# A change to a kernel

A Trainium2 kernel in raw Bass. Each change is traced through the code before it is run; then its result is given, and at the end why.

## The inputs

From the reference program:

~~~python
D_MODEL = 2048
BATCH = 1
SEQ = 512
DEPTH = 2
N_MIXERS = 2
N_A_LAYERS = (DEPTH + 1) // 2
N_B_LAYERS = DEPTH // 2
EPS = 1e-6
EXPAND = 2
CHUNK = 128
A_WIDTH = EXPAND * D_MODEL
A_GROUPS = 16
A_GROUP_DIM = A_WIDTH // A_GROUPS
B_HEAD_DIM = 128
B_HEADS = D_MODEL // B_HEAD_DIM
B_WIDTH = B_HEADS * B_HEAD_DIM
Q_BLOCK = 128
FORGET_BIAS_MEAN = 3.0
kernel_name = "hybrid_gmlp_fox_interleaved"
_drawn_inputs = setup_inputs
def setup_inputs(seed: int = 0) -> dict:
    key = jax.random.key(seed)
    ks = jax.random.split(key, 13)
    f32 = jnp.float32
    x = jax.random.normal(ks[0], (BATCH, SEQ, D_MODEL), f32)
    a_norm_g = 1.0 + 0.05 * jax.random.normal(ks[1], (N_A_LAYERS, D_MODEL), f32)
    a_w_in = jax.random.normal(ks[2], (N_A_LAYERS, D_MODEL, 3 * A_WIDTH), f32) * D_MODEL ** -0.5
    a_v_norm_g = 1.0 + 0.05 * jax.random.normal(ks[3], (N_A_LAYERS, A_WIDTH), f32)
    a_w_s = jax.random.normal(ks[4], (N_A_LAYERS, A_GROUPS, CHUNK, CHUNK), f32) * CHUNK ** -0.5
    a_b_s = 1.0 + 0.1 * jax.random.normal(ks[5], (N_A_LAYERS, A_GROUPS, CHUNK), f32)
    a_w_out = jax.random.normal(ks[6], (N_A_LAYERS, A_WIDTH, D_MODEL), f32) * A_WIDTH ** -0.5
    b_norm_g = 1.0 + 0.05 * jax.random.normal(ks[7], (N_B_LAYERS, D_MODEL), f32)
    b_w_in = jax.random.normal(ks[8], (N_B_LAYERS, D_MODEL, 4 * B_WIDTH + B_HEADS), f32) * D_MODEL ** -0.5
    b_f_bias = FORGET_BIAS_MEAN + 0.5 * jax.random.normal(ks[9], (N_B_LAYERS, B_HEADS), f32)
    b_q_norm_g = 1.0 + 0.05 * jax.random.normal(ks[10], (N_B_LAYERS, B_HEAD_DIM), f32)
    b_k_norm_g = 1.0 + 0.05 * jax.random.normal(ks[11], (N_B_LAYERS, B_HEAD_DIM), f32)
    b_w_out = jax.random.normal(ks[12], (N_B_LAYERS, B_WIDTH, D_MODEL), f32) * B_WIDTH ** -0.5
    return {"x": x, "a_norm_g": a_norm_g, "a_w_in": a_w_in, "a_v_norm_g": a_v_norm_g,
            "a_w_s": a_w_s, "a_b_s": a_b_s, "a_w_out": a_w_out,
            "b_norm_g": b_norm_g, "b_w_in": b_w_in, "b_f_bias": b_f_bias,
            "b_q_norm_g": b_q_norm_g, "b_k_norm_g": b_k_norm_g, "b_w_out": b_w_out}
def setup_inputs(seed=0):
    import zlib
    import numpy as np
    out = dict(_drawn_inputs(seed))
    spreads = {}
    factors = {'a_v_norm_g': 4.413, 'b_norm_g': 3.763, 'b_q_norm_g': 7.548, 'b_k_norm_g': 8.0}
    for name, (base, spread) in spreads.items():
        noise = np.random.default_rng([zlib.crc32(name.encode()), seed]).standard_normal(out[name].shape)
        drawn = base * np.exp(spread * noise) if base else spread * noise
        out[name] = __import__('jax').numpy.asarray(drawn.astype(out[name].dtype))
    for name, factor in factors.items():
        out[name] = (out[name] * factor).astype(out[name].dtype)
    return out
~~~

## The kernel

This version passes the check below. Parts that the changes do not touch are left out, as marked.

~~~python
from contextlib import ExitStack
import concourse.bass as bass
from concourse import mybir
F32 = mybir.dt.float32
F32R = mybir.dt.float32r
BF16 = mybir.dt.bfloat16
ACT = mybir.ActivationFunctionType
ALU = mybir.AluOpType
AX = mybir.AxisListType
ds = bass.ds
P = 128
EPS = 1e-6
def build_trunk(nc, x, a_norm_g, a_w_in, a_v_norm_g, a_w_s, a_b_s, a_w_out,
                b_norm_g, b_w_in, b_f_bias, b_q_norm_g, b_k_norm_g, b_w_out, out):
    SEQ, D = x.shape[1], x.shape[2]
    NT = SEQ // P
# ... lines 17 to 22 left out
    FB = 512
    HF = SEQ // 2
    NF = D // FB
    KP = KC // 2
    KY = AW // P
    VU = AW // (2 * FB)
    ZU = AW // FB
    NU = VU + ZU
# ... lines 31 to 35 left out
    STEPS = NU * 2 * KP
    B0 = NF * KY
    UB = NU
    KIND = ["qk", "vz", "qk", "vz", "qk", "vz", "vz", "qk"]
# ... lines 40 to 42 left out
    NB_U = len(KIND)
    NUT = UB + NB_U
    HG = 4
# ... lines 46 to 66 left out
    with ExitStack() as ctx:
        base = (nc.sbuf_base + 31) // 32 * 32
        def at(name, offset, shape, dt=F32):
            return nc.alloc_sbuf_tensor_at(name, shape, dt, offset=base + offset)
# ... lines 71 to 78 left out
        raw = at("raw", 114688, [P, 4, 4, FB])
# ... lines 80 to 83 left out
        eU = at("eU", 188416, [P, 2, FB])
        cA = at("cA", 192512, [P, 2, FB])
        zs = at("zs", 180224, [P, 2, 6, HF])
        stage = at("stage", 192512, [P, 3, NT, 2 * P])
        y0 = at("y0", 196608, [P, NT, FB])
        vg_row = at("vg_row", 196608, [P, 2, FB])
        junk_v = at("junk_v", 200704, [P, FB])
        ws_raw = at("ws_raw", 202752, [P, 4, P])
        t2 = at("t2", 204800, [P, 2, FB])
        yhl = at("yhl", 0, [P, KY - 4, 2, SEQ], F32R)
        ytail = at("ytail", 180224, [P, 4, 2, SEQ], F32R)
        w_raw = at("w_raw", 114688, [P, R, FB])
        w_hi = at("w_hi", 147456, [P, R, FB], F32R)
        w_lo = at("w_lo", 163840, [P, R, FB], F32R)
        acc = [at(f"acc{f}", (122880, 131072, 139264, 196608)[f], [P, NT, FB]) for f in range(NF)]
        junk_b = at("junk_b", 192512, [P, 2, FB])
# ... lines 100 to 105 stand in the diff
        f_rows = at("f_rows", 196608, [P, 4, SEQ])
        wf_0, wf_1 = (wf_raw[:, :].rearrange("p (k e h) -> p k e h", e=2, h=H)[:, :, e:e + 1, :] for e in range(2))
        wf_parts = [(wf_0, 1.0), (wf_1, 1.0), (wf_0, -1.0), (wf_sum[:, :, :, :], 1.0)]
        rstd_row, f_lin, f_min, f_abs = (f_rows[0:H, i, :] for i in range(4))
        f_log, f_one, cum_T = rstd_row, f_lin, f_abs
        qkT = at("qkT", 0, [P, HG, 2, SEQ])
        qkT_12 = at("qkT_12", 147456, [P, 2, 2, SEQ])
        qkT_14 = at("qkT_14", 163840, [P, 2, 2, SEQ])
        vz = at("vz", 16384, [P, 2, 2, NT, 2 * HD])
        NBK = NT * (NT + 1) // 2
        probs = at("probs", 32768, [P, 2, NBK * P])
        probs_T = at("probs_T", 43008, [P, 2, NBK * P])
        y_s = at("y_s", 53248, [P, 3, 2, SEQ], F32R)
        y_s3 = at("y_s3", 122880, [P, 2, SEQ], F32R)
        accb = [at(f"accb{f}", (65536, 90112, 74752, 99328)[f], [P, NT, FB]) for f in range(NF)]
        cum_row = at("cum_row", 196608, [P, 2, SEQ])
# ... lines 122 to 152 left out
        hrstd = small("hrstd", [P, NT])
# ... lines 154 to 167 left out
        ps = [ctx.enter_context(nc.psum_tensor(f"ps{i}", [P, 4, 512], F32)) for i in range(2)]
        pP, pX, pY, pR = ps[0][:, 0:2, :], ps[0][:, 2:4, :], ps[1][:, 0:2, :], ps[1][:, 2:4, :]
        pR_c = pR.rearrange("p b (c d) -> p (b c) d", d=GD)
        raw_loaded = [sem(f"raw_loaded{s}") for s in range(4)]
        rawb_loaded = [sem(f"rawb_loaded{s}") for s in range(3)]
# ... lines 173 to 176 left out
        lo1_ready = sem("lo1_ready")
# ... lines 178 to 244 left out
        lo_ready = sem("lo_ready")
# ... lines 246 to 259 left out
        qkT_psum = sem("qkT_psum")
        qkT_out = sem("qkT_out")
        qkT_stored = [sem("qkT_stored0"), sem("qkT_stored1")]
        v_b = sem("v_b")
        tanh_b = sem("tanh_b")
        z_b = sem("z_b")
# ... lines 266 to 290 left out
        lastT_ready = sem("lastT_ready")
        attended = sem("attended")
        yb_ready = sem("yb_ready")
        yT_psum = sem("yT_psum")
        yh_ready = sem("yh_ready")
        yl_ready = sem("yl_ready")
        tile2_used = sem("tile2_used")
        half_done = sem("half_done")
        half_added = sem("half_added")
        out_stored = sem("out_stored")
        block = ctx.enter_context(nc.Block())
        def step_of(u, ph, k):
            return (u * 2 + ph) * KP + k
        def first(u):
            return u == 0 or u == UB
        def halves_before(u):
# ... lines 307 to 318 stand in the diff
            own = u >= UB and KIND[u - UB] == "vz"
            return [(e1v if own else e1, c11_ready, 0, 1), (cA, c21_ready, 2, 1),
                    (eU, c12_ready, 0, 0), (e57v if own else e57, c22_ready, 2, 0)]
        buffers = products_of(0)
        def turns_before(u):
            return 4 * sum(KIND[b] == "vz" and KIND[b - 1] == "qk" for b in range(1, u - UB))
        def stores_before(u):
            return 4 * sum(KIND[b - 1] == "vz" for b in range(1, u - UB))
        def bank_of(h):
            if h % 2 or h == 0:
                pair, n = pR, (h + 1) // 2
            else:
                pair, n = pY, h // 2 - 1
            return pair[:, n % 2, :], pair[:, 1 - n % 2, :]
        def before(h):
            return h - 2 if h >= 3 else h - 1 if h == 1 else None
# ... lines 335 to 344 left out
        def _(sp):
            def load_x(n):
                c = n % KP
                if 3 <= n:
                    sp.wait_ge(x_turned, min(n - 2, KP))
                if n >= KP:
                    sp.wait_ge(sq_ready, (n - KP + 1) * NT)
                sp.dma_start(stage[:, n % 3, :, :], x_t[:, :, c * 2 * P:(c + 1) * 2 * P]).then_inc(x_loaded[n % 3], 16)
            def weights(u, row):
                if u < VU:
                    return a_v[row:row + P, u, :, :]
                if u < NU:
                    return a_uz[row:row + P, :, (u - VU) * FB:(u - VU + 1) * FB]
                g0, g1 = HALVES[u - UB]
                c = (0 if KIND[u - UB] == "qk" else 2 * D) + g0 * FB
                apart = D + (g1 - g0) * FB
                o = max(0, c + 2 * apart - 4 * D)
                return b_w_in[0][row:row + P, c - o:c - o + 2 * apart].rearrange("r (s c) -> r s c", s=2)[:, :, o:o + FB]
            def load_step(u, ph, k):
# ... lines 364 to 370 stand in the diff
                    sp.wait_ge(x_turned, KP + 2 * f + 2)
                    sp.wait_ge(sqb_ready, NT * (f + 1))
                elif g >= 4:
                    sp.wait_ge(lo1_ready, g - 3)
                k1, k2 = weights(u, 2 * k * P), weights(u, (2 * k + 1) * P)
                if ph == 0:
                    sp.dma_start(slot[:, 1:3, :], k1).then_inc(loaded, 16)
                    if first(u):
                        sp.dma_start(slot[:, 0, :], k2[:, 0, :]).then_inc(loaded, 16)
                    else:
                        sp.dma_start(slot[:, 0:4:3, :], k2).then_inc(loaded, 16)
                else:
                    q = u * KP + k
                    sp.dma_start(slot[:, 0:4:3, :], k2).then_inc(loaded, 16)
                    sp.wait_ge(t2_stored[q % 2], (q // 2 + 1) * 16)
                    sp.dma_start(slot[:, 2, :], t2_dram[k, :, :]).then_inc(loaded, 16)
            def load_y(k):
                if k < 2:
                    sp.wait_ge(t2_stored[k], VU * KP * 8 + ZU * KP * 8)
                    if k == 0:
                        for s in range(2):
                            sp.wait_ge(yA_stored[s], (ZU - 2) * 16)
                else:
                    sp.wait_ge(yAl_ready, k - 1)
                if k == KY - 8:
                    for s in range(2):
                        sp.wait_ge(yA_stored[s], (ZU - 1) * 16)
                sp.dma_start(t2[:, k % 2, :], yT_dram[k, :, :]).then_inc(y_loaded[k % 2], 16)
            def load(i):
                f, k = i // KY, K_ORDER[i // KY][i % KY]
                if i >= R:
                    sp.wait_ge(lo_ready, i - R + 1)
                sp.dma_start(w_raw[:, i % R, :], a_out[k * P:(k + 1) * P, f * FB:(f + 1) * FB])\
                    .then_inc(w_loaded[i % R], 16)
            def load2(i):
                p, f, k = i // (2 * NF), i // 2 % NF, i % 2
                row = (2 * p + k) * HD
                if i >= R:
                    sp.wait_ge(lo_ready, B0 + i - R + 1)
                sp.dma_start(w2_raw[:, i % R, :], b_out[row:row + HD, f * FB:(f + 1) * FB])\
                    .then_inc(w_loaded[i % R], 16)
            def load_acc(f):
                sp.wait_ge(step_done, step_of(NUT - 1, 1, f // 2 * 3 + 3))
                sp.dma_start(accb[f][:, :, :], x2_dram[f, :, :, :]).then_inc(accb_loaded[f], 16)
# ... lines 415 to 433 left out
            sp.wait_ge(lo1_ready, STEPS - 3)
# ... lines 435 to 437 left out
            for i in range(R, B0):
                f, k = i // KY, i % KY
                load(i)
                if f == 0 and k + 3 < KY - 4:
                    load_y(k + 3)
                if f == 0 and 12 <= k < 24:
                    if k == 12:
                        sp.wait_ge(lo1_ready, STEPS)
                    t, c = (k - 12) % NT, (k - 12) // NT
                    sp.dma_start(acc[c][:, t, :], x_t[:, t, c * FB:(c + 1) * FB]).then_inc(acc_loaded, 16)
                elif f == 1 and k < NT:
                    if k == 0:
                        sp.wait_ge(yA_psum, 2 * ZU)
                    sp.dma_start(acc[3][:, k, :], x_t[:, k, 3 * FB:4 * FB]).then_inc(acc3_loaded, 16)
                elif f == NF - 1 and k in (24, 26, 28):
                    load_step(UB, 0, (k - 24) // 2)
            for u in range(UB, NUT):
                for ph in range(2):
# ... lines 456 to 462 stand in the diff
            load_acc(1)
            for i in range(R, 2 * NF * NP):
                load2(i)
                if i == R or i == R + 2:
                    load_acc(2 + (i - R) // 2)
            for f in range(NF):
                for th in range(2):
                    sp.wait_ge(half_added, (NP - 1) * 2 * NF + 2 * f + th + 1)
                    sp.dma_start(out_t[:, 2 * th:2 * th + 2, f * FB:(f + 1) * FB],
                                 accb[f][:, 2 * th:2 * th + 2, :]).then_inc(out_stored, 16)
            sp.wait_ge(out_stored, 16 * 2 * NF)
        @block.gpsimd
        def _(pool):
            pool.memset(ident[:, :], 0.0).then_inc(const_ready, 1)
            pool.memset(ident_b[:, :], 0.0).then_inc(const_ready, 1)
            pool.memset(mask_b[:, :], 0.0).then_inc(const_ready, 1)
# ... lines 479 to 489 left out
            for i in range(VU):
# ... lines 491 to 501 left out
                for b, (buf, done, t0, n1) in enumerate(buffers):
                    g0 = i * 4 + n1 * 2
                    pool.wait_ge(v_gained, 4 * i + b + 1)
                    for t in range(2):
                        pool.dma_start(v_dram[g0:g0 + 2, :, t0 + t, :].rearrange("g p d -> p g d"),
                                       buf[:, t, :].rearrange("p (g d) -> p g d", g=2)).then_inc(v_stored, 16)
# ... lines 508 to 520 left out
            for j in range(ZU):
# ... lines 522 to 525 left out
                for e, buf in enumerate((cA, eU)):
                    pool.dma_start(buf[:, :, :].rearrange("p s (c d) -> p (s c d)", d=GD),
                                   v_dram[2 * j + e, :, :, :].rearrange("p c d -> p (c d)")).then_inc(v_loaded[e], 16)
                if j < ZU - 1:
                    for e, buf in enumerate((cA, y0[:, 0:2, :])):
                        pool.wait_ge(yA_out, 2 * j + e + 1)
                        pool.dma_start(yT_dram[4 * j + 2 * e:4 * j + 2 * e + 2, :, :].rearrange("k p t -> p k t"),
                                       buf if e else buf[:, :, :]).then_inc(yA_stored[e], 16)
# ... lines 534 to 563 left out
            def first_loads(i):
                if i == 0:
                    for s in range(2):
                        pool.wait_ge(qkT_stored[s], 16 * (H - HG))
# ... lines 568 to 572 left out
                elif i == 6:
                    pool.wait_ge(cum_stored, 16)
                    pool.wait_ge(own_stored, 16 * stores_before(NUT))
                    load_cum(0)
                    load_cum(1)
            def store_products(u):
                if u == NUT - 2:
                    pool.wait_ge(vz_stored, 16 * stores_before(u + 1))
                    pool.wait_ge(own_stored, 16 * stores_before(u + 1))
                (gv, gz), n = HALVES[u - UB], stores_before(u + 1) // 2
                z0, z1, v0, v1 = products_of(u)
                pieces = [(v0, 0, v_b, 1), (v1, 0, v_b, 2), (v1, 1, v_b, 2), (z0, 0, z_b, 1), (z0, 1, z_b, 2),
                          (v0, 1, v_b, 2), (z1, 0, z_b, 2), (z1, 1, z_b, 2)]
                for i, ((buf, _, t0, _), t, ready, count) in enumerate(pieces):
                    pool.wait_ge(ready, n + count)
                    if u + 2 < NUT:
                        pool.wait_ge(step_done, step_of(u + 1, 0, 0) + i + 2)
                    else:
# ... lines 591 to 596 stand in the diff
                    if u == NUT - 2:
                        first_loads(i)
            for u in range(UB + 1, NUT):
                b = u - UB
                if KIND[b - 1] == "vz":
                    store_products(u - 1)
                elif KIND[b] == "vz":
                    qk_power(turns_before(u) // 4)
                    for r in range(HG):
                        h = turns_before(u) + r
                        pool.wait_ge(qkT_out, h + 1)
                        for n, g in enumerate(HALVES[b - 1]):
                            pool.dma_start(qkT_dram[HG * g + r, :, n, :], stg[:, r % 2, n, :])\
                                .then_inc(qkT_stored[r % 2], 16)
                if b == 2:
                    pool.wait_ge(cumT_ready, 1)
                    pool.dma_start(cum_dram, cum_T).then_inc(cum_stored, 16)
            pool.wait_ge(step_done, step_of(NUT - 1, 1, 2))
            load_qkT(2)
            pool.wait_ge(step_done, step_of(NUT - 1, 1, 3))
            load_qkT(3)
            pool.wait_ge(step_done, step_of(NUT - 1, 1, 4))
            load_vz(1)
            pool.wait_ge(vz_stored, 16 * stores_before(NUT))
# ... lines 621 to 633 left out
        def _(act):
# ... lines 635 to 639 left out
            def high(u, ph, k):
                g, n = step_of(u, ph, k), width_of(u, ph)
                act.wait_ge(t_ready, g + 1)
                if g == STEPS:
                    act.wait_ge(step_done, STEPS)
                elif g == STEPS + 1:
                    act.wait_ge(tile_used, B0)
# ... lines 647 to 657 left out
            def x_leave(k):
# ... lines 659 to 662 left out
                if k == KP:
                    act.wait_ge(tile_used, B0 - KY + 4)
                c, gain = k % KP, a_gain if k < KP else b_gain
                turned = pX if KP <= k < 2 * KP - 2 else pR
                for e in range(2):
                    ins = act.activation(zs[:, k % 2, 2 + e:5 + e:2, :],
                                         turned[:, e, :].rearrange("p (h t) -> p h t", h=2),
                                         ACT.Copy, scale=gain[:, 2 * c + e:2 * c + e + 1])
                ins.then_inc(z_ready, 1)
            def x_high1(k):
                c = k % KP
                act.wait_ge(z_ready, k + 1)
                if k >= KP:
                    act.wait_ge(tile_used, B0 - KY + 10 + 2 * c + 1)
# ... lines 677 to 680 left out
            def x_high2(k):
# ... lines 682 to 684 left out
                if k >= KP:
                    act.wait_ge(tile_used, B0)
# ... lines 687 to 693 left out
                    act.wait_ge(x1_ready, KP)
                    act.wait_ge(s4_ready, KP)
                else:
                    act.wait_ge(sq_ready, i * NT)
                for t in range(NT):
                    act.activation(junk_x[:, t, :], stage[:, n % 3, t, :], ACT.Square,
                                   accum_out=ssx8[:, t, c:c + 1]).then_inc(sq_ready, 1)
            def middle_leave(u):
                (p1, *_), _, _, (p57, *_) = products_of(u)
                act.wait_ge(m1_done, u + 1)
                if first(u):
                    act.wait_ge(x1_ready, KP if u == 0 else 2 * KP)
                    act.wait_ge(s4_ready, KP if u == 0 else 2 * KP)
                elif u <= VU:
                    act.wait_ge(v_stored, u * 128)
                elif u < NU:
# ... lines 710 to 715 stand in the diff
                    act.wait_ge(own_stored, 16 * stores_before(u + 1))
                    act.wait_ge(cum_stored, 16)
                act.activation(p1[:, :, :], pP, ACT.Copy).then_inc(e1_ready, 1)
                act.wait_ge(m7_done, u + 1)
                act.activation(p57[:, :, :], pX, ACT.Copy).then_inc(e7_ready, 1)
            def end_leave(u):
                act.wait_ge(m6_done, u + 1)
                if u == 0:
                    act.wait_ge(sq_ready, KP * NT)
                if u > UB:
                    act.wait_ge(qkT_psum, turns_before(u + 1))
                    if stores_before(u + 1):
                        act.wait_ge(vz_stored, 16 * stores_before(u + 1))
                act.activation(eU[:, :, :], pP, ACT.Copy).then_inc(eU_ready, 1)
            def v_gate(i, b):
                buf, done, t0, n1 = buffers[b]
# ... lines 732 to 734 left out
                for t in range(2):
                    act.activation(buf[:, t, :], buf[:, t, :], ACT.Gelu_apprx_tanh,
                                   scale=rstd_a[:, t0 + t:t0 + t + 1]).then_inc(v_gelu, 1)
                for t in range(2):
# ... lines 739 to 741 left out
                    act.activation(junk_v[:, :], buf[:, t, :], ACT.Square,
                                   accum_out=vsq[:, t0 + t, 2 * i + n1:2 * i + n1 + 1]).then_inc(vsq_ready, 1)
            def z_gate(j, h):
                z, z_done, t0, _ = buffers[h]
# ... lines 746 to 754 left out
                for t in range(2):
                    ins = act.activation(y0[:, t0 + t, :], z[:, t, :], ACT.Tanh, scale=hrstd_a[:, t0 + t:t0 + t + 1])
                ins.then_inc(tanh_ready, 1)
                act.wait_ge(m_done, VU + j + 1)
                for t in range(2):
                    ins = act.activation(m[:, t, :], m[:, t, :], ACT.Gelu_apprx_tanh,
                                         scale=rstd_a[:, t0 + t:t0 + t + 1])
                ins.then_inc(gelu_ready, 1)
            def v_scale(j, e):
                buf = (cA, eU)[e]
# ... lines 765 to 767 left out
                m = buf[:, :, :].rearrange("p s (c d) -> p (s c) d", d=GD)
                for c in range(NT):
                    ins = act.activation(m[:, c, :], m[:, c, :], ACT.Copy, scale=vrstd[:, c:c + 1])
                ins.then_inc(v_scaled, 1)
# ... lines 772 to 774 left out
            def y_high(k):
                act.wait_ge(y_loaded[k % 2], (k // 2 + 1) * 16)
                if k == 0:
                    act.wait_ge(step_done, STEPS - KP)
                elif k == KC:
                    act.wait_ge(step_done, STEPS)
# ... lines 781 to 843 left out
            def x_square_b(f, t):
# ... lines 845 to 849 left out
                if n == 0:
                    act.wait_ge(tile_used, B0 - KY + 4)
# ... lines 852 to 855 left out
            act.wait_ge(step_done, STEPS - 1)
# ... lines 857 to 860 left out
            for f in range(NF):
                for k in range(KY):
                    if f * KY + k + LEAD < B0:
# ... lines 864 to 895 left out
                elif k < 7:
                    x_square_b(NF - 1, k - 3)
            middle_leave(UB)
            x_high2(KP + 1)
            x_high2(KP + 2)
            for k in range(1, KP):
                high(UB, 1, k)
                if k + 2 < KP:
                    x_high2(KP + k + 2)
            def qk_square(n, u, i):
                buf, done, t0, _ = products_of(u)[i]
                c = 4 * n + QK_ORDER.index(i)
                act.wait_ge(done, u + 1)
                if c == 0:
                    act.wait_ge(rstd_ready, 1)
                if c >= 2:
# ... lines 912 to 919 stand in the diff
                for t in range(2):
                    ins = act.activation(stg[:, c % 2, t, :], buf[:, t, :], ACT.Square,
                                         scale=rstd[:, t0 + t, :])
                ins.then_inc(qk_squares, 1)
            def qk_turned(h):
                act.wait_ge(qkT_psum, h + 1)
                if h % HG < 2:
                    act.wait_ge(qkss_ready, h // HG * 4 + 4)
                if h >= 2:
                    act.wait_ge(qkT_stored[h % 2], 32 * (h // 2))
                if h == 0:
                    act.wait_ge(gain_ready, 1)
                act.activation(stg[:, h % 2, 0, :], pR[:, 0, :], ACT.Copy)
                act.activation(stg[:, h % 2, 1, :], pR[:, 1, :], ACT.Copy, scale=gk_col).then_inc(qkT_out, 1)
            def v_scale_b(u, i):
                buf, done, t0, _ = products_of(u)[2 + i]
                act.wait_ge(done, u + 1)
                for t in range(2):
                    ins = act.activation(buf[:, t, :], buf[:, t, :], ACT.Copy, scale=rstd[:, t0 + t, :])
                ins.then_inc(v_b, 1)
            def z_tanh(u, i):
                buf, done, t0, _ = products_of(u)[i]
                n = stores_before(u + 1) // 4
                act.wait_ge(done, u + 1)
# ... lines 944 to 954 stand in the diff
                    act.wait_ge(consts_loaded, 112)
                elif n == 3:
                    act.wait_ge(wf_sum_low, 1)
                w, sign = wf_parts[n]
                act.activation(wf_hl[:, n, :, 0:2 * H].rearrange("p k (d h) -> p k d h", d=2),
                               w.broadcast_to([P, KP, 2, H]), ACT.Copy, scale=sign).then_inc(wf_hi_ready, 1)
            def forget_exp():
                act.wait_ge(f_step, 4)
                act.activation(f_abs, f_lin, ACT.Abs, bias=fb_col[0:H, :]).then_inc(f_act, 1)
                act.wait_ge(f_act, 1)
                act.activation(f_abs, f_abs, ACT.Exp, scale=-1.0).then_inc(f_act, 1)
            def forget_log():
                act.wait_ge(f_act, 2)
                act.activation(f_abs, f_abs, ACT.Ln, bias=1.0).then_inc(f_act, 1)
            def exps(h):
                s = side_of(h)
                for n, i in enumerate(Q_ROWS[0:3]):
                    p = probs[:, s, row_at[i]:row_at[i] + (i + 1) * P]
                    act.wait_ge(logits, 3 * h + n + 1)
                    act.activation(p, p, ACT.Exp, scale=-1.0, bias=nmin[:, s, i:i + 1],
                                   accum_out=rsum[:, s, i:i + 1]).then_inc(probs_ready, 1)
            def last_exp(h):
# ... lines 977 to 979 left out
                act.activation(p, p, ACT.Exp, scale=-1.0, bias=nmin[:, s, 1:2],
                               accum_out=rsum[:, s, 1:2]).then_inc(last_probs, 1)
            def probs_turned(h):
                one, two = bank_of(h)
                act.wait_ge(probsT_psum, h + 1)
                for b, bank in enumerate((one, two)):
                    ins = act.activation(probs_T[:, side_of(h), b * 4 * P:(b + 1) * 4 * P], bank, ACT.Copy)
                ins.then_inc(probsT_ready, 1)
# ... lines 988 to 998 left out
            for u in range(UB + 1, NUT):
                b = u - UB
                turns = KIND[b] == "vz" and KIND[b - 1] == "qk"
                for ph in range(2):
                    for k in range(KP):
                        high(u, ph, k)
                        if ph == 0:
                            store_t2(u, k)
                            if k == 0:
                                end_leave(u - 1)
                                if u - 1 > UB and KIND[b - 2] == "qk" and KIND[b - 1] == "vz":
                                    qk_turned(turns_before(u) - 1)
# ... lines 1011 to 1018 left out
                            elif k <= 4:
                                if b == 3 and k == 1:
                                    forget_log()
                                qk_square(turns_before(u) // 4, u - 1, QK_ORDER[k - 1])
                        else:
                            if k == 0:
                                middle_leave(u)
                            if turns and 5 <= k:
                                qk_turned(turns_before(u) + k - 5)
# ... lines 1028 to 1031 left out
                            if u == NUT - 1:
# ... lines 1033 to 1047 left out
            def split2(i):
                act.wait_ge(w_loaded[i % R], (B0 + i) // R * 16 + 16)
                if i >= R:
                    act.wait_ge(tile2_used, i - R + 1)
                elif i == 0:
                    act.wait_ge(step_done, step_of(NUT - 1, 1, KP - 1))
                act.activation(w2_hi[:, i % R, :], w2_raw[:, i % R, :], ACT.Copy).then_inc(hi_ready, 1)
            def own_turned(r):
                h = H - HG + r
                act.wait_ge(qkT_psum, h + 1)
                act.activation(qkT_of(h)[:, 0, :], pX[:, 0, :], ACT.Copy)
                act.activation(qkT_of(h)[:, 1, :], pX[:, 1, :], ACT.Copy, scale=gk_col).then_inc(qkT_out, 1)
# ... lines 1060 to 1062 left out
            end_leave(NUT - 1)
            split2(2)
            split2(3)
            for p in range(1, NP + 1):
                e, o, m = 2 * p, 2 * p + 1, 2 * NF * (p - 1)
                for i in range(2 * NF):
# ... lines 1069 to 1078 left out
                    if p == 1 and 2 <= i < 6:
                        qk_square(NP // 2 - 1, NUT - 1, QK_ORDER[i - 2])
# ... lines 1081 to 1094 left out
        def _(pe):
# ... lines 1096 to 1107 left out
            def wait_pR(u):
# ... lines 1109 to 1114 left out
                elif u > UB and turns_before(u) > turns_before(u - 1):
                    pe.wait_ge(qkT_out, turns_before(u))
                else:
                    pe.wait_ge(c11_ready, u)
            def first_half(u, k):
                g, one, end = step_of(u, 0, k), k == 0, k == KP - 1
                pe.wait_ge(lo1_ready, g + 1)
# ... lines 1122 to 1155 left out
            def second_half(u, k):
                last = u == NUT - 1
                g, one, end = step_of(u, 1, k), k == 0, k == KP - 1
                pe.wait_ge(lo1_ready, g + 1)
# ... lines 1160 to 1248 left out
            def tile(i, S, hi, lo, start, stop):
                s = i % R
                pe.wait_ge(lo_ready, i + 1)
# ... lines 1252 to 1296 left out
            def turn_head(h, u, dst):
# ... lines 1298 to 1303 left out
                mm.then_inc(qkT_psum, 1)
# ... lines 1305 to 1329 left out
            def score(h):
# ... lines 1331 to 1335 left out
                if h == 0:
                    pe.wait_ge(c11_ready, NUT)
                elif h == 2:
                    pe.wait_ge(c12_ready, NUT)
# ... lines 1340 to 1417 left out
            for u in range(UB + 1, NUT):
# ... lines 1419 to 1421 left out
                for k in range(KP):
                    second_half(u, k)
                    if KIND[b] == "vz" and KIND[b - 1] == "qk" and 3 <= k < 7:
                        h = turns_before(u) + k - 3
# ... lines 1426 to 1436 left out
            def half_block(p, f, th):
                m = (p * NF + f) * 2 + th
                if m == 0:
                    pe.wait_ge(eU_ready, NUT)
                elif m == 1:
                    pe.wait_ge(c21_ready, NUT)
# ... lines 1443 to 1447 left out
                for k in range(2):
                    n = (p * NF + f) * 2 + k
                    pe.wait_ge(lo_ready, B0 + n + 1)
# ... lines 1451 to 1483 left out
            for p in range(1, NP + 1):
                for i in range(2 * NF):
                    if p < NP:
                        heads(p, i - (p == 1))
                    if i == 0 and 3 <= p < 7:
# ... lines 1489 to 1491 left out
                        turn_head(h, NUT - 1, pX)
                    half_block(p - 1, i // 2, i % 2)
        @block.vector
        def _(dve):
            def sums(u, ph, k):
                g = step_of(u, ph, k)
                m = raw_of(g)
                dve.wait_ge(*raw_wait(g))
                if ph == 0:
                    dve.tensor_tensor(m[:, 0:2, :], m[:, 0:2, :], m[:, 1:3, :], ALU.add).then_inc(t_ready, 1)
                else:
                    dve.tensor_tensor(m[:, 1, :], m[:, 3, :], m[:, 2, :], ALU.add).then_inc(t_ready, 1)
            def sum_t2(u, k):
                g, q = step_of(u, 0, k), u * KP + k
# ... lines 1506 to 1508 left out
                dve.tensor_tensor(t2[:, q % 2, :], raw_of(g)[:, 0, :], raw_of(g)[:, 2, :], ALU.add)\
                    .then_inc(t2_ready, 1)
            def low_halves(u):
                g = step_of(u, 0, 0)
                for i, (done, count) in enumerate(((hi1_half, halves_before(u) + 1), (hi1_ready, g + 1))):
                    r = slice(2 * i, 2 * i + 2)
                    dve.wait_ge(done, count)
                    ins = dve.tensor_tensor(u_lo[:, u_of(g), r, :], raw_of(g)[:, r, :],
                                            u_hi[:, u_of(g), r, :].bitcast(F32), ALU.subtract)
                ins.then_inc(lo1_ready, 1)
            def low(u, ph, k):
                g, n = step_of(u, ph, k), width_of(u, ph)
                dve.wait_ge(hi1_ready, g + 1)
                dve.tensor_tensor(u_lo[:, u_of(g), 0:n, :], raw_of(g)[:, 0:n, :],
                                  u_hi[:, u_of(g), 0:n, :].bitcast(F32), ALU.subtract).then_inc(lo1_ready, 1)
            def x_sums(k):
# ... lines 1525 to 1529 left out
                dve.scalar_tensor_tensor(z2[:, c, 0, :], z[:, 0, :], -1.0, z[:, 5, :], ALU.mult, ALU.subtract)\
                    .then_inc(s2_ready, 1)
                dve.wait_ge(s2_ready, k + 1)
                dve.scalar_tensor_tensor(z2[:, c, 1, :], z[:, 3, :], -1.0, z2[:, c, 0, :], ALU.mult, ALU.subtract)\
                    .then_inc(s4_ready, 1)
                dve.wait_ge(x1h_ready, k + 1)
                if k >= KP:
                    dve.wait_ge(tile_used, B0 - KY + 12 + 2 * min(c, KP - 3))
# ... lines 1538 to 1546 left out
            def x_stats_a():
                dve.wait_ge(sq_ready, KP * NT)
                dve.tensor_reduce(msx_a[:, 0, :], ssx8[:, :, :], AX.X, ALU.add).then_inc(means_ready, 1)
                dve.wait_ge(means_ready, 1)
                dve.tensor_scalar(msx_a[:, 1, :], msx_a[:, 0, :], 1.0 / D, EPS, ALU.mult, ALU.add)\
                    .then_inc(means_ready, 1)
                dve.wait_ge(rstda_ready, 1)
                dve.tensor_scalar(hrstd_a[:, :], rstd_a[:, :], 0.5, None, ALU.mult).then_inc(hrstda_ready, 1)
            def sum_57(u):
                e = products_of(u)[3][0]
                dve.wait_ge(e7_ready, u + 1)
                if first(u):
                    dve.wait_ge(step_done, step_of(u, 1, 0))
                else:
                    dve.wait_ge(m5_done, u if u < UB else u - 1)
                dve.tensor_tensor(e[:, :, :], e[:, :, :], pY, ALU.add).then_inc(e57_ready, 1)
            def sum_11(u):
                e = products_of(u)[0][0]
                dve.wait_ge(e1_ready, u + 1)
                dve.wait_ge(step_done, step_of(u + 1, 0, 0) if first(u) else step_of(u, 1, 0))
                dve.tensor_tensor(e[:, :, :], e[:, :, :], pR, ALU.add).then_inc(c11_ready, 1)
            def sums_end(u):
# ... lines 1569 to 1577 left out
                dve.tensor_tensor(cA[:, :, :], eU[:, :, :], pX, ALU.add).then_inc(c21_ready, 1)
                dve.wait_ge(e57_ready, u + 1)
                dve.scalar_tensor_tensor(e[:, :, :], e[:, :, :], -1.0, eU[:, :, :], ALU.mult, ALU.subtract)\
# ... lines 1581 to 1583 left out
                else:
                    dve.wait_ge(step_done, step_of(u + 1, 0, 0))
                dve.scalar_tensor_tensor(eU[:, :, :], eU[:, :, :], -1.0, pY, ALU.mult, ALU.subtract)\
                    .then_inc(c12_ready, 1)
            def v_gain(i, b):
                buf, _, t0, n1 = buffers[b]
                dve.wait_ge(vg_loaded, i * 16 + 16)
                dve.wait_ge(vsq_ready, (4 * i + b + 1) * 2)
                dve.tensor_tensor(buf[:, :, :], buf[:, :, :], vg_row[:, n1:n1 + 1, :].broadcast_to([P, 2, FB]), ALU.mult)\
                    .then_inc(v_gained, 1)
            def v_stats():
                dve.tensor_reduce(vms[:, 0, :], vsq[:, :, :], AX.X, ALU.add).then_inc(means_ready, 1)
                dve.wait_ge(means_ready, 3)
                dve.tensor_scalar(vms[:, 1, :], vms[:, 0, :], 1.0 / AW, EPS, ALU.mult, ALU.add).then_inc(means_ready, 1)
            def z_silu(j, h):
                t0 = 2 * h
                dve.wait_ge(tanh_ready, 2 * j + h + 1)
                dve.scalar_tensor_tensor(y0[:, t0:t0 + 2, :], y0[:, t0:t0 + 2, :], 1.0, buffers[h][0][:, :, :],
                                         ALU.add, ALU.mult).then_inc(silu_ready, 1)
            def z_times_u(j, h):
                t0 = 2 * h
                dve.wait_ge(silu_ready, 2 * j + h + 1)
                dve.wait_ge(gelu_ready, 2 * j + h + 1)
                for t in range(2):
                    ins = dve.scalar_tensor_tensor(y0[:, t0 + t, :], y0[:, t0 + t, :], hrstd_a[:, t0 + t:t0 + t + 1],
                                                   buffers[2 + h][0][:, t, :], ALU.mult, ALU.mult)
                if h == 1:
                    ins.then_inc(y0_ready, 1)
            def mix_leave(j, e):
# ... lines 1613 to 1617 left out
                dve.scalar_tensor_tensor(m, pR_c, bs_col[:, g:g + 1], m, ALU.add, ALU.mult).then_inc(y_ready, 1)
# ... lines 1619 to 1696 left out
            def split(i):
                dve.wait_ge(hi_ready, i + 1)
                dve.tensor_tensor(w_lo[:, i % R, :], w_raw[:, i % R, :], w_hi[:, i % R, :].bitcast(F32),
                                  ALU.subtract).then_inc(lo_ready, 1)
            def add_out(f):
# ... lines 1702 to 1706 left out
                for b in range(2):
                    o = acc[f][:, 2 * b:2 * b + 2, :]
                    ins = dve.tensor_tensor(o, ps[f % 2][:, 2 * b:2 * b + 2, :], o, ALU.add)
                    if f == NF - 1:
                        ins.then_inc(sum3_out, 1)
                if f < NF - 1:
                    ins.then_inc(sum_out, 1)
            def x_means():
                dve.wait_ge(sqb_ready, NF * NT)
                dve.tensor_reduce(msx[:, 0, :], ssx[:, :, :], AX.X, ALU.add).then_inc(means_ready, 1)
                dve.wait_ge(means_ready, 5)
                dve.tensor_scalar(msx[:, 1, :], msx[:, 0, :], 1.0 / D, EPS, ALU.mult, ALU.add).then_inc(means_ready, 1)
                dve.wait_ge(consts_loaded, 96)
                dve.scalar_tensor_tensor(gk_col, qg_col, -SCALE, kg_col, ALU.mult, ALU.mult).then_inc(gain_ready, 1)
            dve.wait_ge(step_done, STEPS - 1)
# ... lines 1722 to 1724 left out
            for f in range(NF):
                for k in range(KY):
                    if f * KY + k + LEAD < B0:
# ... lines 1728 to 1767 left out
            for k in range(KP):
# ... lines 1769 to 1780 left out
                elif k == 6:
                    dve.wait_ge(rstd_ready, 1)
                    dve.tensor_scalar(hrstd[:, :], rstd[:, :, 0], 0.5, None, ALU.mult).then_inc(hrstd_ready, 1)
            sum_t2(UB + 1, 0)
            def qk_sum(n, u, i):
                c = 4 * n + QK_ORDER.index(i)
                dve.wait_ge(qk_squares, c + 1)
                dve.tensor_reduce(qkss[:, i, :, :],
                                  stg[:, c % 2, :, :].rearrange("p t (h d) -> p t h d", d=HD), AX.X, ALU.add)\
                    .then_inc(qkss_ready, 1)
            def qk_mean(n, i):
                dve.wait_ge(qkss_ready, 4 * n + QK_ORDER.index(i) + 1)
                dve.tensor_scalar(qkms[:, i, :], qkss[:, i, :, :].rearrange("p t h -> p (t h)"), 1.0 / HD, EPS,
                                  ALU.mult, ALU.add).then_inc(qkms_ready, 1)
            def qk_norm(n, u, i):
                buf, _, t0, _ = products_of(u)[i]
                c = 4 * n + QK_ORDER.index(i) + 1
                dve.wait_ge(qkr_ready, c)
                r = qkr[:, i, :, :, 0]
                dve.tensor_tensor(r, r, rstd[:, t0:t0 + 2, :].broadcast_to([P, 2, HG]), ALU.mult).then_inc(qkr_scaled, 1)
                dve.wait_ge(qkr_scaled, c)
                m = buf[:, :, :].rearrange("p t (h d) -> p (t h) d", d=HD)
                for t in range(2):
                    ins = dve.tensor_tensor(m[:, t * HG:(t + 1) * HG, :], m[:, t * HG:(t + 1) * HG, :],
                                            qkr[:, i, t, :, :].broadcast_to([P, HG, HD]), ALU.mult)
                ins.then_inc(qk_normed, 1)
            def z_half(u, i):
# ... lines 1808 to 1814 stand in the diff
                dve.tensor_tensor(wf_sum[:, :, :, :], wf_0, wf_1, ALU.add).then_inc(wf_sum_low, 1)
            def wf_low(n):
                w, sign = wf_parts[n]
                dve.wait_ge(wf_hi_ready, n + 1)
                if n == 3:
                    dve.wait_ge(wf_sum_low, 1)
                dve.scalar_tensor_tensor(wf_hl[:, n, :, 2 * H:3 * H], w[:, :, 0, :], sign,
                                         wf_hl[:, n, :, 0:H].bitcast(F32), ALU.mult, ALU.subtract).then_inc(wf_sum_low, 1)
            def forget_rows():
                dve.wait_ge(own_stored, 64)
                dve.wait_ge(rstdT_psum, 1)
                dve.tensor_copy(rstd_row, pR[0:H, 1, :]).then_inc(f_step, 1)
            def forget_leave():
                dve.wait_ge(f_psum, 1)
                dve.wait_ge(f_step, 1)
                dve.tensor_copy(f_abs, pR[2 * H:3 * H, 0, :]).then_inc(f_step, 1)
                dve.wait_ge(f_step, 2)
                dve.tensor_tensor(f_lin, pR[0:H, 0, :], f_abs, ALU.add).then_inc(f_step, 1)
                dve.wait_ge(f_step, 3)
                dve.tensor_tensor(f_lin, f_lin, rstd_row, ALU.mult).then_inc(f_step, 1)
                dve.wait_ge(f_step, 4)
                dve.tensor_scalar(f_min, f_lin, fb_col[0:H, :], 0.0, ALU.add, ALU.min).then_inc(f_step, 1)
            def forget_sums():
# ... lines 1838 to 1842 left out
                dve.tensor_tensor_scan(cum_T, f_one, f_log, 0.0, ALU.mult, ALU.add).then_inc(cumT_ready, 1)
            def row_logits(h):
# ... lines 1845 to 1847 left out
                for n, i, bank, c in ((1, 3, one, 0), (2, 2, two, 0), (2, 0, two, 3 * P)):
                    w = (i + 1) * P
                    dve.wait_ge(scores, 2 * h + n)
                    dve.tensor_tensor_reduce(out=probs[:, s, row_at[i]:row_at[i] + w], in0=bank[:, c:c + w],
                                             in1=cum_row[:, h % 2, 0:w], scale=1.0, scalar=3e38, op0=ALU.add,
                                             op1=ALU.min, accum_out=nmin[:, s, i:i + 1]).then_inc(logits, 1)
            def last_row_logits(h):
# ... lines 1855 to 1857 left out
                dve.tensor_tensor_reduce(out=probs[:, s, row_at[1]:row_at[1] + 2 * P], in0=one[:, 0:2 * P],
                                         in1=cum_row[:, h % 2, 0:2 * P], scale=1.0, scalar=3e38, op0=ALU.add,
                                         op1=ALU.min, accum_out=nmin[:, s, 1:2]).then_inc(last_logits, 1)
            def row_scales(h):
# ... lines 1862 to 1866 left out
                dve.tensor_tensor(rinv[:, s, :], rinv[:, s, :], hrstd[:, :], ALU.mult).then_inc(rinv_ready, 1)
            def gate_head(h):
# ... lines 1869 to 1874 left out
                for t in range(NT):
                    ins = dve.scalar_tensor_tensor(yb[:, e, t, :], two[:, t * P:(t + 1) * P], rinv[:, s, t:t + 1],
                                                   vz[:, p % 2, 1, t, e * HD:(e + 1) * HD], ALU.mult, ALU.mult)
                ins.then_inc(yb_ready, 1)
# ... lines 1879 to 1883 left out
            for u in range(UB + 1, NUT):
                b = u - UB
                n = turns_before(u) // HG
# ... lines 1887 to 1913 left out
                for k in range(KP):
                    if k + 1 < KP:
                        sums(u, 1, k + 1)
                    elif u + 1 < NUT:
                        sums(u + 1, 0, 0)
                    if u == NUT - 1:
# ... lines 1920 to 1926 left out
                    if k == KP - 1 and u + 1 < NUT:
# ... lines 1928 to 1932 left out
                    elif k == 1 and u < NUT - 1:
# ... lines 1934 to 1944 left out
                    elif u == NUT - 1:
# ... lines 1946 to 1958 left out
            def split2(i):
                dve.wait_ge(hi_ready, B0 + i + 1)
                dve.tensor_tensor(w2_lo[:, i % R, :], w2_raw[:, i % R, :], w2_hi[:, i % R, :].bitcast(F32),
                                  ALU.subtract).then_inc(lo_ready, 1)
            def add_half(m):
# ... lines 1964 to 1971 left out
                dve.tensor_tensor(o, (pP, pX)[th], o, ALU.add).then_inc(half_added, 1)
# ... lines 1973 to 1975 left out
            sums_end(NUT - 1)
            split2(2)
            split2(3)
            for p in range(1, NP + 1):
                e, o, m = 2 * p, 2 * p + 1, 2 * NF * (p - 1)
                for i in range(2 * NF):
# ... lines 1982 to 1991 left out
                    if p == 1:
                        if 3 <= i < 7:
                            qk_sum(NP // 2 - 1, NUT - 1, QK_ORDER[i - 3])
                            qk_mean(NP // 2 - 1, QK_ORDER[i - 3])
                    elif p == 2:
                        if i in (2, 3, 6, 7):
                            qk_norm(NP // 2 - 1, NUT - 1, QK_ORDER[(i - 2) % 4 if i < 4 else i - 4])
# ... lines 1999 to 2029 left out
~~~

## The check

Each version is built for the chip and then run in the instruction-level simulator with its race detector on. The run must end, and the outputs must be finite and agree with the reference within bounds. A version can fail by a data race, a semaphore race, a deadlock, NaN or inf, wrong values, a read of memory that it has not written, or a refusal by the build. The simulator fills memory that was never written with NaN and refuses most reads of bytes that still belong to an earlier tile.

## Change 1, to the kernel above

~~~diff
--- before.py
+++ after.py
@@ -100,6 +100,7 @@
         e1v = at("e1v", 196608, [P, 2, FB])
         e57v = at("e57v", 200704, [P, 2, FB])
         stg = at("stg", 114688, [P, 2, 2, FB])
+        z_t = at("z_t", 180224, [P, 2, 2, FB])
         wf_raw = at("wf_raw", 114688, [P, KC * H])
         wf_sum = at("wf_sum", 115712, [P, KP, 1, H])
         wf_hl = at("wf_hl", 116224, [P, 4, KP, 3 * H], F32R)
@@ -307,12 +308,31 @@
             return u - 1 if u <= UB else u - 2
         def width_of(u, ph):
             return 4 if first(u) == (ph == 1) else 3
+        slot_of, use_of, user_of = {}, {}, {}
+        last_use, uses = {}, [0] * 4
+        for g in range(NUT * 2 * KP):
+            if g < STEPS:
+                pick = g % 4
+            elif g < STEPS + 3:
+                pick = g - STEPS + 1
+            else:
+                fourth = g < step_of(UB + 1, 0, 0) or step_of(UB + 4, 0, 4) <= g < step_of(UB + 5, 0, 0) or \
+                    g >= step_of(UB + 6, 0, 4)
+                pick = min(range(0 if fourth else 1, 4),
+                           key=lambda n: last_use[n] if n or last_use[0] >= STEPS else STEPS - 1)
+            slot_of[g], user_of[g] = pick, last_use.get(pick)
+            last_use[pick] = g
+            uses[pick] += 1
+            use_of[g] = uses[pick]
         def raw_of(g):
-            return raw[:, g % 4, :, :] if g < STEPS else raw[:, 1 + (g - STEPS) % 3, :, :]
+            return raw[:, slot_of[g], :, :]
         def raw_wait(g):
-            if g < STEPS:
-                return raw_loaded[g % 4], (g // 4 + 1) * 32
-            return rawb_loaded[(g - STEPS) % 3], ((g - STEPS) // 3 + 1) * 32
+            n = slot_of[g]
+            if g < STEPS or n == 0:
+                return raw_loaded[n], use_of[g] * 32
+            return rawb_loaded[n - 1], (use_of[g] - STEPS // 4) * 32
+        def fourth_done(u):
+            return max(g for g in slot_of if slot_of[g] == 0 and g < step_of(u, 0, 0)) + 1
         def u_of(g):
             return g % 2 if g < STEPS else (g + 1) % 2
         def products_of(u):
@@ -364,7 +384,13 @@
                 g = step_of(u, ph, k)
                 slot, loaded = raw_of(g), raw_wait(g)[0]
                 if g >= STEPS + 3:
-                    sp.wait_ge(lo1_ready, g - 2)
+                    if slot_of[g] == 0 and user_of[g] < STEPS:
+                        sp.wait_ge(lo_ready, B0)
+                    else:
+                        sp.wait_ge(lo1_ready, user_of[g] + 1)
+                    if slot_of[g] == 0 and turns_before(u):
+                        for n in range(2):
+                            sp.wait_ge(qkT_stored[n], 32 * (turns_before(u) // 2))
                 elif g >= STEPS:
                     f = g - STEPS
                     sp.wait_ge(x2_stored[f], 16)
@@ -456,7 +482,7 @@
                     for k in range(KP):
                         if step_of(u, ph, k) >= STEPS + 3:
                             load_step(u, ph, k)
-            sp.wait_ge(lo1_ready, STEPS + NB_U * 2 * KP - 2)
+            sp.wait_ge(lo1_ready, last_use[3] + 1)
             for i in range(R):
                 load2(i)
             load_acc(0)
@@ -591,6 +617,8 @@
                         pool.wait_ge(step_done, step_of(u + 1, 0, min(i + 2, KP - 1)))
                     if u == UB + 1 and i == 4:
                         pool.wait_ge(consts_loaded, 96)
+                        for r in range(2):
+                            pool.wait_ge(qkT_stored[r], 32 * (turns_before(u + 1) // 2))
                         pool.dma_start(wf_raw[:, :], wf_dram).then_inc(consts_loaded, 16)
                     pool.dma_start(vz_dram[int(ready is z_b), gz if ready is z_b else gv, :, t0 + t, :], buf[:, t, :])\
                         .then_inc(own_stored if 0 < i < 5 else vz_stored, 16)
@@ -710,6 +738,7 @@
                     act.wait_ge(y0_ready, u - VU)
                 elif KIND[u - UB] == "qk":
                     act.wait_ge(qkT_psum, turns_before(u))
+                    act.wait_ge(z_b, stores_before(u + 1) // 2)
                 elif u == UB + 1:
                     act.wait_ge(x2_stored[NF - 1], 16)
                 else:
@@ -912,8 +941,8 @@
                     act.wait_ge(qkss_ready, c - 1)
                 if c == 4:
                     act.wait_ge(f_psum, 1)
-                elif c > 4 and c % 4 < 2:
-                    act.wait_ge(z_b, stores_before(u + 1) // 2)
+                elif n != 1 and c % 4 < 2:
+                    act.wait_ge(lo1_ready, fourth_done(u + 1))
                 for s in range(2):
                     if c and c % 4 < 2:
                         act.wait_ge(qkT_stored[s], 32 * 2 * n)
@@ -944,11 +973,11 @@
                 if u == UB + 1:
                     act.wait_ge(hrstd_ready, 1)
                 if i == 0:
-                    for s in range(2):
-                        act.wait_ge(qkT_stored[s], 32 * (turns_before(u + 1) // 2))
-                    act.wait_ge(z_b, 2 * n)
+                    act.wait_ge(qkT_psum, turns_before(u + 1))
+                    if n:
+                        act.wait_ge(z_b, 2 * n)
                 for t in range(2):
-                    ins = act.activation(stg[:, i, t, :], buf[:, t, :], ACT.Tanh, scale=hrstd[:, t0 + t:t0 + t + 1])
+                    ins = act.activation(z_t[:, i, t, :], buf[:, t, :], ACT.Tanh, scale=hrstd[:, t0 + t:t0 + t + 1])
                 ins.then_inc(tanh_b, 1)
             def wf_high(n):
                 if n == 0:
@@ -1808,7 +1837,7 @@
                 buf = products_of(u)[i][0]
                 n = stores_before(u + 1) // 2 + i
                 dve.wait_ge(tanh_b, n + 1)
-                dve.scalar_tensor_tensor(buf[:, :, :], stg[:, i, :, :], 1.0, buf[:, :, :], ALU.add, ALU.mult)\
+                dve.scalar_tensor_tensor(buf[:, :, :], z_t[:, i, :, :], 1.0, buf[:, :, :], ALU.add, ALU.mult)\
                     .then_inc(z_b, 1)
             def wf_add():
                 dve.wait_ge(consts_loaded, 112)
~~~

### Trace

**Step 1. The hunks in order.**
- `z_t` is a new SBUF name at 180224, [P,2,2,FB], 8192 bytes, ending at 188416.
- `slot_of`, `use_of`, `user_of`, `last_use` and `uses` now choose the raw slot. `raw_of` and `raw_wait` (`raw_loaded`, `rawb_loaded`) follow them, and `fourth_done` is new.
- `load_step` waits on the slot's own last user, on `lo_ready` at first reuse of slot 0, and on `qkT_stored`.
- The wait before `load2` becomes `last_use[3] + 1`.
- The `wf_raw` DMA gains `qkT_stored` waits.
- `middle_leave` gains a `z_b` wait for qk units.
- `qk_square` swaps its `z_b` wait for `lo1_ready`.
- `z_tanh` writes `z_t`, with new waits.
- `z_half` reads `z_t`.

**Step 2. Constants.** KP=8, VU=4, ZU=8, NU=UB=12, STEPS=192, B0=128, NUT=20. qk units are 12, 14, 16, 19 and vz units are 13, 15, 17, 18. `turns_before` for units 13..20 is 0,4,4,8,8,12,12,12. `stores_before` for 14..20 is 0,4,4,8,8,12,16. Raw slots 0..3 start at 114688, 122880, 131072, 139264. `stg`, `wf_raw`, `wf_sum`, `wf_hl` (ending 122368) and `w_raw` all lie in slot 0.

**Step 3. Slot choice by hand.** The fourth slot is allowed for g<208, 260..271 and g>=292.
- g=192,193,194 take 1,2,3. At 195 slot 0's key is 191 against 192,193,194, so slot 0 is taken. 196,197,198 take 1,2,3, and 199, 203, 207 take 0.
- 208..259 rotate 1,2,3, so 257→2, 258→3, 259→1.
- 260→0 (user 207), 261→2, 262→3, 263→1, 264→0, 268→0, 271→1.
- 272→2, 273→3, 274→1, up to 289→1, 290→2, 291→3.
- 292→0, 293→1, 294→2, 295→3, up to 316→0, 317→1, 318→2, 319→3.

From g=196 on, every slot is reused after its user's `low`, since the load waits for `lo1_ready >= user+1`. The old `g - 2` was exactly user+1 with three slots, so the meaning is kept.

**Step 4. Do the load counts match?** Slot 0 has 48 uses before 192. g=195 is use 49, waiting `raw_loaded[0] >= 1568`. Each `load_step` adds 16+16 in either phase, which gives 49*32. Slot 1 at g=192 is use 49 and waits `(49-48)*32 = 32` on `rawb_loaded[0]`; g=196 waits 64. Two uses of one slot are never in flight together because of the `lo1_ready` wait, so an early part-count cannot satisfy a wait; the Trainium skill's DMA page warns about that when in-flight DMAs share a semaphore.

**Step 5. First reuse of slot 0, g=195.** The last tenant is `w_raw`. The load waits `lo_ready >= 128`, which `split(127)` raises after `hi_ready`, so both readers are done. All 128 weight loads are issued earlier on SP, and none needs step 195. No cycle appears.

**Step 6. Slot 0 passing to `stg` in unit 13.** `qk_square` with n=0 and c=0,1 waits `lo1_ready >= fourth_done(13) = 208`. That is `low` of g=207, the last step of unit 12. ACT is already past `high` of unit 13's early steps there, so DVE can reach it. Closed.

**Step 7. `stg` passing to `wf_raw`.** Formerly `z_b` implied that the head stores had left. The pool DMA at i=4 of `store_products(13)` now waits both `qkT_stored` at 32*(4//2)=64. Heads 0..3 give two heads times two DMAs times 16, which is 64 each. Pool issued those stores in its u=13 pass, before this point. `qk_turned(3)` runs at ACT's unit 14, k=0. No wait points backwards.

**Step 8. `wf_hl` passing to `stg`.** `qk_square` c=4 waits `f_psum`. c=5 takes no branch but is behind c=4 on ACT. Does n=1 need `fourth_done`? No slot 0 step lies in 208..259, so nothing needs ordering.

**Step 9. `stg` passing back to raw, g=260.** SP waits `lo1_ready >= 208` and `qkT_stored[n] >= 32*(8//2)=128`. Heads 4..7 bring each semaphore from 64 to 128. Can SP starve them? The last, `qk_turned(7)`, runs at ACT (16,0,0) and needs steps up to 256, loaded before 260; pool's stores for unit 15 precede `store_products(15)`. g=292 waits 192, the total after head 11, whose turn comes at (18,0,0), step 288. The same argument holds. `qk_square` also writes `stg` and `qk_sum` reads it, but `qk_turned` waits `qkss_ready` before overwriting it, so the stores cover those accesses.

**Step 10. Raw back to `stg` for n=2 and n=3.** n=2 has u=16: `fourth_done(17)` is 269. n=3 has u=19: `fourth_done(20)` is 317, with `qkT_stored` 64*3=192. Both are reachable: unit 16's squares come on ACT after `high` of all unit 16's steps, and unit 19's squares stand in the p=1 loop.

**Step 11. The wait before `load2`.** It rises from 318 to 320. Formerly slot 3's last use was 317 ((317-192)%3=2); now it is 319. So `w2_raw`, whose allocation is left out, is consistent with slot 3. Could 320 deadlock? `split2(2)` and `split2(3)` stand after the step loops; the calls for 0 and 1 are not printed. `split2(0)` waits `step_done >= 319`, which fits a place after `high(19,1,7)`. `load_acc` follows on SP and serves `accb` only. No printed line makes step 319 wait for `load2`.

**Step 12. What lies under `z_t`?** `zs` and `ytail` overlap it. The definitions of `e1` and `e57` are omitted, but the space between 180224 and `eU` at 188416 and the added waits fit them being there. The risk is tested as if so.
- Write after the qk unit's readers: `z_tanh` i=0 waits `qkT_psum >= turns_before(u+1)`: u=13→4, 15→8, 17→12, 18→12. These are the transposes of all heads in the previous qk unit, made after `qk_norm`.
- Write after `z_half`: `z_b >= 2n` with n=0,1,2,3; unit 18 waits 6, both halves of unit 17.
- qk product written after `z_half` reads: `middle_leave` waits `z_b` 2, 4, 8 for units 14, 16, 19. The `p57` copy follows on ACT.
- `zs`: `middle_leave(UB)` already waits `x1_ready` and `s4_ready` at 16.

**Step 13. Can the new `z_b` wait hang?** `middle_leave(14)` is at ph=1, k=0, and needs `z_half(13,0)` and `z_half(13,1)`. Their call sites on DVE are left out. `middle_leave(18)` already needed `own_stored` 192, hence `z_b` for half 0 in the first phase; half 1 is not proved by that. It would hang, for instance, if DVE put half 1 behind `sum_57(u)` or `sum_11(u)`. That remains an unseen spot, not a fault.

**Step 14. Operands.** `z_half` takes two SBUF fp32 tensors starting at partition 0, and ACT writes SBUF. Each `z_t[:, i]` is written under that name before `z_half` reads it, by `tanh_b >= n+1`.

**Step 15. Weighing.** No printed line shows a fault. The riskiest new access is the raw load into slot 0 at g=260 over `stg`, closed by `sp.wait_ge(qkT_stored[n], 32 * (turns_before(u) // 2))`. Next is `z_t` over the qk products, closed by the `qkT_psum` and `z_b` waits. The residual risk is a hang or race in the omitted call sites and allocations. The forecast is a pass.

Verdict before the run: it passes the check (chance of passing: 82 in 100).

### Result

The version passed the check. It also gave the right result on a Trainium2 chip.

## Why change 1 passed

A near version failed with a data race:

~~~text
RaceCondition: Single-core race (core 0)
WRITE(w2_raw_101) without proper synchronization with prior op WRITE(raw_55) that updates rawb_loaded2 to 1200, but this WRITE only waited on rawb_loaded2 >= 1184. Both are SDMA packets (numbered per (queue, engine) ring, over the whole run, in the order their producers registered them): prior is packets on HWDGE queue of SP (qSPDynamicHW) engines 0,1,2,3,4,5,6,7,8,9,10,11,12,13,14,15 (#823 on engine 0); current is packets on HWDGE queue of SP (qSPDynamicHW) engines 0,1,2,3,4,5,6,7,8,9,10,11,12,13,14,15 (#825 on engine 0): same ring (engine 0), but no packet from #823 up to (not including) #82 [cut]
[cut]
~~~

From that version to this one:

~~~diff
--- before.py
+++ after.py
@@ -483,5 +483,5 @@
                         if step_of(u, ph, k) >= STEPS + 3:
                             load_step(u, ph, k)
-            sp.wait_ge(lo1_ready, STEPS + NB_U * 2 * KP - 2)
+            sp.wait_ge(lo1_ready, last_use[3] + 1)
             for i in range(R):
                 load2(i)
~~~

The place easiest to break is the hand-over of raw slot 3 to `w2_raw` at the end of the weight steps. Under the old rotation slot 3 was last filled for g=317, so the constant 192+128-2=318 covered it. The new choice fills it for g=319: from 295 it takes every fourth step. `sp.wait_ge(lo1_ready, last_use[3] + 1)` therefore waits 320, which requires the low half of step 319, itself computed from that load.

The near version kept 318. Its message pairs `WRITE(w2_raw_101)` with `WRITE(raw_55)` raising `rawb_loaded2` to 1200, ordered only to 1184. Slot 3 is used 38 times from g=192 (4+17+3+7+7), so 1184=37*32 ends the use at g=315, and 1200 is the first of g=319's two DMAs.

The deciding rule, from the DMA page of the Trainium skill, is that two DMAs on one queue that write the same bytes are not ordered by it; the queue is no substitute for a wait on the first one's completion semaphore, which SP gets here through VectorE's `lo1_ready`. The message agrees, finding the same ring insufficient. That `w2_raw` lies over slot 3 is shown by the message, its allocation being left out.

Elsewhere, slot 0's returns to the raw loads from `w_raw` and `stg` are held by `lo_ready` and `qkT_stored`, and its passing from the raw loads to `stg` is held by the `fourth_done` waits.

The trace in hindsight. The forecast was right. Step 11 decided it: old last use 317, new last use 319, wait 320. Step 13 is false in "hence z_b for half 0 in the first phase; half 1 is not proved by that". `own_stored` is raised for pieces 1 to 4, and piece 4, `(z0, 1, z_b, 2)`, waits count 2. So 192 at `middle_leave(18)` already needs `z_b` 6, both halves of unit 17. The order at units 14, 16 and 19 still rested on left-out call sites, and the pass settles that no hang arises there in the simulator. Steps 11 and 12 rested on the unprinted allocations of `w2_raw`, `e1` and `e57`. The near message confirms the first, and the second stays likely.

To carry over. When a change alters which ring slot each step uses, recompute the last user of every slot and check each later wait that guards other data placed over it, especially constants derived from the old rotation.
